# Two-layer trunk with sequence mixers and sixteen-expert routed mixture-of-experts blocks

A Trainium2 kernel in Tile, and a series of changes to it. Each change is traced through the code, then its result is given.

The kernel runs 512 tokens through two sequence mixers, each followed by a routed block of 16 experts. Float32 operands are split into a high and a low F32R half, and `mm3` accumulates three matmuls per product in PSUM. In `experts`, one-hot matmuls collect up to 128 tokens per expert, weight pieces stream through a few shared tags, experts 0 to 13 store their outputs to `self.yd`, and experts 14 and 15 stay on chip for `moe`. `overflow` is a conditional block for experts with more than 128 tokens, `gather` adds expert rows to the residual by accumulating indirect DMA, and `ln_sums` normalises the result. Semaphores come from tracked reads and writes of tiles, and each tag's slots are handed out in first-write order.

## The kernel

This version passes the check below. Parts that the changes do not touch are left out, as marked.

~~~python
from contextlib import ExitStack
import numpy as np
import concourse.bass as bass
import concourse.tile as tile
from concourse import mybir
from concourse.masks import make_identity
F32 = mybir.dt.float32
F32R = mybir.dt.float32r
BF16 = mybir.dt.bfloat16
I32 = mybir.dt.int32
AF = mybir.ActivationFunctionType
ALU = mybir.AluOpType
AX = mybir.AxisListType
PSUM = bass.MemoryType.PSUM
DRAM = bass.MemoryType.DRAM
ALPHA = 4.0 ** 0.25
EPS = 1e-5
MAGIC = 12582912.0
LOG2E = 1.4426950408889634
TWO_PI = 6.283185307179586
S5_AT = 1, 1, 2
QK_AT = 1, 3
NLAST = 2
def _f(x):
    return float(np.float32(x))
# ... lines 26 to 38 left out
class Trunk:
    def __init__(self, ctx, tc, I, out, dbg=None, stop=None):
        self.tc, self.nc, self.I, self.out = tc, tc.nc, I, out
        self.dbg = dbg or {}
        self.stop = stop
        self.piece_i = 0
# ... lines 45 to 47 left out
        def pool(name, bufs=1, **kw):
            return ctx.enter_context(tc.tile_pool(name=name, bufs=bufs, **kw))
        self.cp = pool("const")
        self.sp = pool("data")
        self.ps = pool("psum", space=PSUM)
        self.dr = pool("dram", space=DRAM)
        self.consts()
    BUFS = {"raw": 1, "raw2": 1, "wh": 2, "wl": 2, "x8": 4, "ca": 2, "s2": 9, "a": 9,
            "t": 5, "pt": 8, "xr": 4}
    def t(self, tag, shape, dtype=F32):
        self.n += 1
        return self.sp.tile(shape, dtype, tag=tag, bufs=self.BUFS[tag], name=f"{tag}_{self.n}")
    def sm(self, tag, shape, dtype=F32, bufs=2):
        self.n += 1
        return self.sp.tile(shape, dtype, tag=tag, bufs=bufs, name=f"{tag}_{self.n}")
    def p(self, tag, shape, dtype=F32):
        self.n += 1
        return self.ps.tile(shape, dtype, tag=tag, bufs=2,
                            name=f"{tag}_{self.n}")
    def D(self, name, ap):
        if name in self.dbg:
            self.nc.sync.dma_start(self.dbg[name], ap)
    def consts(self):
        nc, cp, I = self.nc, self.cp, self.I
        self.s5prm = cp.tile([128, 3, 32], F32, name="s5prm")
        nc.gpsimd.dma_start(self.s5prm, I["s5p"])
        self.ident = cp.tile([128, 128], F32, name="ident")
        make_identity(nc, self.ident)
        self.identb = cp.tile([128, 128], BF16, name="identb")
        nc.vector.tensor_copy(self.identb, self.ident)
        mf = self.t("t", [128, 128])
        nc.gpsimd.memset(mf, 0.0)
        nc.gpsimd.affine_select(mf, mf, pattern=[[-1, 128]], compare_op=ALU.is_ge,
                                fill=-1e30, base=0, channel_multiplier=1)
        self.maskqk = cp.tile([128, 128], BF16, name="maskqk")
        nc.vector.tensor_copy(self.maskqk, mf)
        mg = self.t("t", [128, 128])
        nc.gpsimd.memset(mg, 0.0)
        nc.gpsimd.affine_select(mg, mg, pattern=[[1, 128]], compare_op=ALU.is_ge,
                                fill=-1e30, base=0, channel_multiplier=-1)
        self.maskjt = cp.tile([128, 128], BF16, name="maskjt")
        nc.vector.tensor_copy(self.maskjt, mg)
        tr = self.t("t", [128, 128])
        nc.gpsimd.memset(tr, 1.0)
        nc.gpsimd.affine_select(tr, tr, pattern=[[1, 128]], compare_op=ALU.is_gt,
                                fill=0.0, base=0, channel_multiplier=-1)
        self.tri = cp.tile([128, 128], BF16, name="tri")
        nc.vector.tensor_copy(self.tri, tr)
        self.onesb = cp.tile([128, 128], BF16, name="onesb")
# ... lines 97 to 99 left out
        for i in range(2):
            for base in (-64 * i, -64 * i - 32):
                nc.gpsimd.affine_select(sl[:, i], sl[:, i], pattern=[[-1, 8]], compare_op=ALU.not_equal,
                                        fill=1.0, base=base, channel_multiplier=1)
        self.sel = cp.tile([128, 2, 8], F32R, name="sel")
        nc.vector.tensor_copy(self.sel, sl)
        self.onesr = cp.tile([128, 1], F32R, name="onesr")
        nc.vector.tensor_copy(self.onesr, self.onesb[:, 0:1])
        self.ones = cp.tile([128, 1], F32, name="ones")
        nc.gpsimd.memset(self.ones, 1.0)
        self.nhalf = cp.tile([128, 1], F32, name="nhalf")
        nc.gpsimd.memset(self.nhalf, -0.5)
        self.sgn2 = cp.tile([128, 1], F32, name="sgn2")
        nc.gpsimd.memset(self.sgn2[0:64], 1.0)
        nc.gpsimd.memset(self.sgn2[64:128], -1.0)
        self.low = cp.tile([128, 5, 4, 4], BF16, name="low")
# ... lines 116 to 118 left out
        self.eoff = cp.tile([128, 16], F32, name="eoff")
        nc.gpsimd.iota(self.eoff, pattern=[[1, 16]], base=0, channel_multiplier=0,
                       allow_small_or_imprecise_dtypes=True)
        self.rover = cp.tile([128, 4], F32, name="rover")
        nc.gpsimd.iota(self.rover, pattern=[[128, 4]], base=2048, channel_multiplier=1,
                       allow_small_or_imprecise_dtypes=True)
        self.rgap = cp.tile([128, 4], F32, name="rgap")
        nc.vector.tensor_scalar(self.rgap, self.rover, -1.0, 2560.0, op0=ALU.mult, op1=ALU.add)
        self.iota1 = cp.tile([128, 128], F32, name="iota1")
        nc.gpsimd.iota(self.iota1, pattern=[[1, 128]], base=1, channel_multiplier=0,
                       allow_small_or_imprecise_dtypes=True)
        self.yd = self.dr.tile([2561, 1024], F32, name="yd")
        self.yo = [self.dr.tile([6145, 512], F32, name=f"yo{i}") for i in range(2)]
        self.cd = self.dr.tile([8192, 16], F32, name="cd")
        self.co = self.dr.tile([8192, 16], F32, name="co")
        self.xr = [None] * 4
    def router_consts(self):
# ... lines 136 to 142 left out
        self.rw = cp.tile([128, 2, 8, 20], F32, name="rw")
        self.rs = cp.tile([128, 2, 20], F32, name="rs")
        self.rb = cp.tile([128, 2, 20], F32, name="rb")
# ... lines 146 to 157 left out
    def zero_rows(self, i):
# ... lines 159 to 169 left out
        if i < NLAST:
            nc.sync.dma_start(last[:, 2 * i:2 * i + 2, :], z[:, None, :].to_broadcast([128, 2, 512]))
    def split(self, h, l, src, scale=None, eng=None):
        nc = self.nc
        if scale is None:
            a = nc.scalar.copy(h, src)
            b = (eng or nc.vector).tensor_sub(l, src, h.bitcast(F32))
            return a, b
        else:
            nc.scalar.activation(h, src, AF.Copy, scale=scale)
            nc.vector.scalar_tensor_tensor(l, src, scale, h.bitcast(F32),
                                           op0=ALU.mult, op1=ALU.subtract)
    def prefetch(self, shape, *a, **kw):
        self.ahead.append(self.load_piece(shape, *a, fresh=True, **kw))
    def load_piece(self, shape, htag="wh", ltag="wl", rtag="raw", eng=None, fresh=False, chunks=None, at=None, deps=None):
        nc = self.nc
        if self.ahead and not fresh:
            return self.ahead.pop(0)
        src = self.I["w"][self.piece_i if at is None else at]
        self.piece_i += at is None
        if rtag == "a":
            n = shape[1] // 2
            raws = [self.t("a", [128, 1024]) for _ in range(2)]
            for i, raw in enumerate(raws):
                nc.sync.dma_start(raw, src[:, i * 1024:(i + 1) * 1024])
            h = self.t(htag, shape, F32R)
            l = self.t(ltag, shape, F32R)
            for i, raw in enumerate(raws):
                cs = np.s_[:, i * n:(i + 1) * n, :]
                self.split(h[cs], l[cs], raw.rearrange("p (a b) -> p a b", a=n), eng=eng)
            return h, l
        raw = self.t(rtag, [128, 2048])
        h = self.t(htag, shape, F32R)
        l = self.t(ltag, shape, F32R)
        rv = raw.rearrange("p (a b) -> p a b", a=shape[1])
        if chunks is None:
            nc.sync.dma_start(raw, src)
            for ins, d in zip(self.split(h, l, rv, eng=eng), deps or ()):
                if d is not None:
                    self.after(ins, [d])
        else:
            sv = src.rearrange("p (a b) -> p a b", a=shape[1])
            n = shape[1] // 4
            for c in range(4):
                cs = np.s_[:, c * n:(c + 1) * n, :]
                nc.sync.dma_start(rv[cs], sv[cs])
                chunks(c)
                self.split(h[cs], l[cs], rv[cs])
        return h, l
    def mm3(self, ps, a, b, first, last, ai, bi):
        nc = self.nc
        aH, aL = a
        bH, bL = b
        nc.tensor.matmul(ps, lhsT=aH[ai], rhs=bH[bi], start=first, stop=False)
        nc.tensor.matmul(ps, lhsT=aH[ai], rhs=bL[bi], start=False, stop=False)
        nc.tensor.matmul(ps, lhsT=aL[ai], rhs=bH[bi], start=False, stop=last)
    def load_ln(self, i):
        nc = self.nc
        g = self.t("a", [128, 1024])
        nc.sync.dma_start(g, self.I["ln"][2 * i:2 * i + 1, :].to_broadcast([128, 1024]))
        b = self.t("a", [128, 1024])
        nc.sync.dma_start(b, self.I["ln"][2 * i + 1:2 * i + 2, :].to_broadcast([128, 1024]))
        return g, b
    def rstd(self, ve):
        rs = self.sm("lnrs", [128, 1])
        self.last_pow = self.nc.gpsimd.tensor_tensor(rs, ve, self.nhalf, op=ALU.pow)
        return rs
    def ln_stats(self, y):
        V = self.nc.vector
        st = self.sm("lnst", [128, 2, 6])
        for i in range(2):
            V.bn_stats(st[:, i, :], y[:, i * 512:(i + 1) * 512])
        mv = self.sm("lnmv", [128, 2])
        V.bn_aggr(mv, st)
        ve = self.sm("lnve", [128, 1])
        V.tensor_scalar(ve, mv[:, 1:2], EPS, None, op0=ALU.add)
        return mv[:, 0:1], self.rstd(ve)
    def ln_apply(self, y, gb, mu, rs):
        V = self.nc.vector
        g, b = gb
        V.scalar_tensor_tensor(y, y, mu, g, op0=ALU.subtract, op1=ALU.mult)
        V.scalar_tensor_tensor(y, y, rs, b, op0=ALU.mult, op1=ALU.add)
    def ln_sums(self, y, s, gb):
        nc = self.nc
        V = nc.vector
        g, b = gb
        mu = self.sm("lnmu", [128, 1], bufs=4)
        V.tensor_scalar(mu, s[:, 0:1], s[:, 1:2], -1.0 / 1024, op0=ALU.add, op1=ALU.mult)
        yield
        q = self.sm("lns", [128, 1], bufs=4)
        junk = self.t("t", [128, 1024], BF16)
        self.last_act = nc.scalar.activation(junk, y, AF.Square, bias=mu, accum_out=q)
        V.scalar_tensor_tensor(y, y, mu, g, op0=ALU.add, op1=ALU.mult)
        ve = self.sm("lnve", [128, 1])
        V.tensor_scalar(ve, q, 1.0 / 1024, EPS / ALPHA ** 2, op0=ALU.mult, op1=ALU.add)
        rs = self.rstd(ve)
        yield
        self.last_ln = V.scalar_tensor_tensor(y, y, rs, b, op0=ALU.mult, op1=ALU.add)
        yield
    def proj_T(self, w, cols, x):
        ps = self.p("pj", [128, 512])
        for k in range(8):
            self.mm3(ps, w, (x[k // 4][0], x[k // 4][1]), k == 0, k == 7,
                     np.s_[:, k, cols], np.s_[:, k % 4, :])
        return ps
    def proj_tok(self, x, evac, eng=None):
        w = self.load_piece([128, 8, 256], eng=eng)
        for tp in range(2):
            ps = self.p("pj", [128, 2, 256])
            for i in range(2):
                tb = 2 * tp + i
# ... lines 281 to 283 left out
            evac(tp, ps)
            yield
    def gate_rows(self, w, x, m):
        ps = self.p("sm", [m, 512])
        for k in range(8):
            self.mm3(ps, w, x[k // 4], k == 0, k == 7, np.s_[:, k, :], np.s_[:, k % 4, :])
        return ps
    def small_w(self, name, m):
        nc = self.nc
        raw = self.t("t", [128, 8 * 40])
        nc.sync.dma_start(raw[:, :8 * m], self.I[name])
        h = self.t("pt", [128, 8, 40], F32R)
        l = self.t("pt", [128, 8, 40], F32R)
        self.split(h[:, :, :m], l[:, :, :m], raw[:, :8 * m].rearrange("p (a b) -> p a b", a=8))
        return h[:, :, :m], l[:, :, :m]
# ... lines 299 to 308 left out
    def row_pair(self, src, name):
        nc = self.nc
        r = self.t("t", [128, 512], F32R)
        nc.gpsimd.memset(r.bitcast(F32), 0.0)
        nc.scalar.activation(r[0:8], src, AF.Copy, scale=-1.0)
        nc.vector.scalar_tensor_tensor(r[32:40], src, -1.0, r[0:8].bitcast(F32),
                                       op0=ALU.mult, op1=ALU.subtract)
        return r
    def mixer0(self):
# ... lines 318 to 320 left out
        def load_x(c):
            for i in (2 * c, 2 * c + 1):
                q, k = i // 4, i % 4
                nc.sync.dma_start(raw[q][:, k, :], self.I["xT"][q][:, k, :])
                sp = self.split(x[q][0][:, k, :], x[q][1][:, k, :], raw[q][:, k, :])
                if i == 0:
                    self.first_x = sp[1]
        ud = [self.dr.tile([8, 128, 64], F32, name=f"ud{b}") for b in range(4)]
# ... lines 329 to 355 left out
            def evac_v(tp, ps):
                vt = self.t("a", [128, 2, 2, 256], F32R)
                self.split(vt[:, 0], vt[:, 1], ps)
                vv.append(vt)
# ... lines 360 to 384 left out
    def fox_pair(self, pr, x, v, cneg):
# ... lines 386 to 392 left out
        for hh in range(2):
# ... lines 394 to 396 left out
            P = []
# ... lines 398 to 428 left out
    def s5_tmp(self, shape=(128, 32), dtype=F32):
        return self.sm("s5t", list(shape), dtype, bufs=11)
    def s5_exp(self, x, deps=()):
        nc, T = self.nc, self.s5_tmp
        xc = T()
# ... lines 434 to 457 left out
    def s5_params(self):
        nc, I, T, cp = self.nc, self.I, self.s5_tmp, self.cp
        V = nc.vector
# ... lines 461 to 463 left out
        def keep(n=None):
            m = 32 * (n or 1)
            at[0] += m
            v = box[:, at[0] - m:at[0]]
            return v if n is None else v.rearrange("p (a b) -> p a b", a=n)
# ... lines 469 to 487 left out
        def horner(coefs):
            q = T()
            V.tensor_scalar(q, x2, coefs[-1], None, op0=ALU.mult)
            for c in coefs[-2:0:-1]:
                V.scalar_tensor_tensor(q, q, c, x2, op0=ALU.add, op1=ALU.mult)
            return q
# ... lines 494 to 506 left out
        PR, PI = keep(9), keep(9)
# ... lines 508 to 521 left out
        ZR, ZI = keep(), keep()
# ... lines 523 to 559 left out
        CS = []
        for i in range(2):
            C_, S_ = keep(9), keep(9)
# ... lines 563 to 575 left out
    def s5_batch(self, b, ud):
        nc, I, s5 = self.nc, self.I, self.s5
        V, G = nc.vector, nc.gpsimd
        E = V if b == 0 else G
# ... lines 580 to 606 left out
        def rows(x):
            return x.rearrange("p g s c -> p g (s c)")
# ... lines 609 to 611 left out
        WT = self.t("xr", [128, 8, 128])
# ... lines 613 to 617 left out
        CP = self.t("xr", [128, 8, 8, 16])
# ... lines 619 to 623 left out
        TT = self.t("xr", [128, 8, 128])
        last = G.memset(TT, 0.0)
        for q in range(2):
# ... lines 627 to 631 left out
            KT = self.t("pt", [16, 4, 128])
# ... lines 633 to 636 left out
        U = self.t("s2", [128, 8, 64])
        nc.sync.dma_start(U, ud.rearrange("s (c g) j -> (s c) g j", g=8))
        C = self.t("s2", [128, 8, 64])
        S = self.t("s2", [128, 8, 64])
# ... lines 641 to 668 left out
        XH = self.t("s2", [128, 8, 64])
# ... lines 670 to 679 left out
        yd = self.dr.tile([8, 128, 64], F32, name=f"yd5_{b}")
# ... lines 681 to 719 left out
    def after(self, ins, deps):
        for d in deps:
            self.tc.add_manual_dep(ins.ins, d.ins.name, mybir.DependencyInfo(
                mybir.DependencyClass.NoSync, mybir.DependencyReason.DATA), reason="slot order")
    def out_proj(self, cat, xsrc, lnid, deps):
        nc = self.nc
        W = []
# ... lines 727 to 769 left out
    def route(self, tb, layer, gb, lT, mu, rs, first):
        nc = self.nc
        V = nc.vector
# ... lines 773 to 806 left out
        V.tensor_copy(selb, sel.rearrange("p a b -> p (a b)"))
        spl = self.split(xs[0], xs[1], x)
        if tb == 0:
            self.selbs, self.cm, self.xs, self.ses = [], [], [], []
            self.rows = self.sm("rrow", [128, 4, 2])
            self.pos = self.sm("rpos", [128, 4, 2], I32)
        self.selbs.append(selb)
        self.xs.append(xs)
        cnt = self.p("sm", [128, 16])
        for i in range(tb + 1):
            nc.tensor.matmul(cnt, lhsT=self.tri if i == tb else self.onesb, rhs=self.selbs[i],
                             start=i == 0, stop=i == tb)
        s16 = sel.rearrange("p a b -> p (a b)")
        cm = self.sm("rcm", [128, 16], bufs=8)
        cmi = V.scalar_tensor_tensor(cm, cnt, 1.0, s16, op0=ALU.add, op1=ALU.mult)
        self.routed = spl[0], cmi
        if tb == 3:
            self.after(spl[1], [cmi])
        self.cm.append(cm)
        v = self.sm("rv", [128, 16])
        V.scalar_tensor_tensor(v, cnt, 16.0, self.eoff, op0=ALU.mult, op1=ALU.add)
        sv = self.sm("rsv", [128, 16])
        rows = self.rows[:, tb]
        ssum = self.sm("rss", [128, 1])
# ... lines 831 to 836 left out
        V.tensor_reduce(gs, ex[:, 0, :], axis=AX.X, op=ALU.add)
        se = self.sm("rse", [128, 16], bufs=5)
        self.ses.append(se)
        es = self.sm("res", [128, 1])
        V.scalar_tensor_tensor(se, ex[:, 1:5, :].rearrange("p a b -> p (a b)"), 1.0, s16,
                               op0=ALU.mult, op1=ALU.mult, accum_out=es)
        V.tensor_tensor(es, es, gs, op=ALU.mult)
        V.reciprocal(es, es)
        V.tensor_scalar(se, se, es, 1.0 / ALPHA, op0=ALU.mult, op1=ALU.mult)
        def scatter(r, deps=False):
            ins = nc.gpsimd.indirect_dma_start(
                out=self.cd[:, :], out_offset=bass.IndirectOffsetOnAxis(ap=pos[:, r:r + 1], axis=0),
                in_=se, in_offset=None)
            if deps:
                self.after(ins, [self.last_pow])
        for r in range(2):
            if tb < 2 or tb == 2 and r == 0:
                scatter(r)
            else:
                self.later.append(lambda r=r: scatter(r, tb < 3))
        if tb == 3:
# ... lines 858 to 863 left out
    def flush(self):
        for f in self.later:
            f()
        self.later = []
    def sources(self):
        V = self.nc.vector
        T = lambda dt=F32: self.sm("rsr", [128, 4, 2], dt, bufs=4)
        rows, d, last, e = self.rows, T(), T(), T(I32)
        V.tensor_scalar(e, self.pos, 15, None, op0=ALU.bitwise_and)
        V.tensor_scalar(last, e, 15.5 - NLAST, None, op0=ALU.is_ge)
        V.scalar_tensor_tensor(last, rows, 2047.5, last, op0=ALU.is_lt, op1=ALU.mult)
        V.tensor_copy(d[:, :, 0], self.rover)
# ... lines 876 to 884 left out
        V.tensor_copy(self.src, rows)
    MOE_TAGS = (("wh", "wl"), ("x8", "x8"))
    MOE_RAW = "raw", "ca", "ca"
    def moe_piece(self, base, i, j):
        return self.load_piece([128, 2, 1024] if i % 3 == 2 else [128, 4, 512], *self.MOE_TAGS[j % 2],
                               "raw2" if j == 3 else self.MOE_RAW[(j - (j > 3)) % 3], at=base + i,
                               eng=self.nc.gpsimd if i % 3 == 2 and 2 < i < 42 else None,
                               deps=self.routed if j == 3 else (None, self.routed[1]) if j in (1, 2) else None)
    def hidden(self, gu):
        nc = self.nc
        th = self.t("t", [128, 256])
        nc.scalar.activation(th, gu[:, 0:256], AF.Tanh, scale=0.5)
        nc.vector.scalar_tensor_tensor(th, th, 1.0, gu[:, 0:256], op0=ALU.add, op1=ALU.mult)
        nc.vector.scalar_tensor_tensor(th, th, 0.5, gu[:, 256:512], op0=ALU.mult, op1=ALU.mult)
        tp = self.p("sm", [128, 2, 128])
        for k in range(2):
            nc.tensor.transpose(tp[:, k, :], th[:, k * 128:(k + 1) * 128], self.ident)
        return tp
    def tok_T(self, x):
        for q in range(2):
            tp = self.p("tp", [128, 4, 128])
            for k in range(4):
                kk = q * 4 + k
                self.nc.tensor.transpose(tp[:, k, :], x[:, kk * 128:(kk + 1) * 128], self.ident)
            yield q, tp
    def dispatch(self, cms, ks, back=None):
        nc = self.nc
        n = len(cms) * 128
        ohs = []
        for i in range(2):
            oh = self.t("t", [128, 2, n], F32R)
            for j in range(2):
                for m, c in enumerate(cms):
                    ins = nc.vector.tensor_scalar(oh[:, j, m * 128:(m + 1) * 128], self.iota1, c[2 * i + j], None,
                                                  op0=ALU.is_equal)
                    if len(self.banked) == 4:
                        self.after(ins, [self.banked[3][1]])
                ohs.append(oh[:, j, :])
        for m in range(n // 128 if back is not None else 0):
            tp = self.p("tp", [128, 512])
            for tb in range(4):
                nc.tensor.transpose(tp[:, tb * 128:(tb + 1) * 128], ohs[tb][:, m * 128:(m + 1) * 128].bitcast(F32),
                                    self.ident)
            o = self.t("pt", [128, 512], F32R)
            nc.scalar.copy(o, tp)
# ... lines 930 to 939 left out
    def dispatch_first(self):
# ... lines 941 to 948 left out
        for q in range(4):
            tp = self.p(("pj", "mm")[q % 2], [128, 2, 256])
            self.banks.append(tp)
            for k in range(2):
                cs = slice((2 * q + k) * 128, (2 * q + k + 1) * 128)
                for tb in range(3):
                    for i in range(2):
                        nc.tensor.matmul(tp[:, k, :], lhsT=self.xs[tb][i][:, cs], rhs=ohs[tb],
                                         start=k + tb + i == 0, stop=False)
                yield
    def onehots(self, oh, tb):
        for m in range(2):
            self.nc.vector.tensor_scalar(oh[:, m * 128:(m + 1) * 128], self.iota1, self.cm[tb][:, m:m + 1], None,
                                         op0=ALU.is_equal)
    def dispatch_rest(self):
        for q, tp in enumerate(self.banks):
            for k in range(2):
                cs = slice((2 * q + k) * 128, (2 * q + k + 1) * 128)
                for i in range(2):
                    self.nc.tensor.matmul(tp[:, k, :], lhsT=self.xs[3][i][:, cs], rhs=self.oh3,
                                          start=False, stop=k + i == 2)
            yield q, tp
    def pair_parts(self, p, out, back=None):
        cms = [[c[:, e:e + 1] for c in self.cm] for e in (2 * p, 2 * p + 1)]
        for q, tp in self.dispatch(cms, 2, back) if p else self.dispatch_rest():
            if p % 2:
                hl = [self.t("s2", [128, 2, 256], F32R) for _ in range(2)]
            else:
                if q % 2 == 0:
                    full = [self.t("xr", [128, 4, 256], F32R) for _ in range(2)]
                hl = [f[:, (q % 2) * 2:(q % 2) * 2 + 2, :] for f in full]
            self.banked.append(self.split(hl[0], hl[1], tp))
            for k in range(2):
                out.append((hl[0][:, k, :], hl[1][:, k, :]))
            yield
    def experts(self, layer):
        nc = self.nc
        yd = self.yd[0:2048, :].rearrange("(p e) d -> e p d", e=16)
        base = self.piece_i
        x = []
        self.banked = []
        self.onehots(self.oh3, 3)
        for _ in self.pair_parts(0, x):
            pass
        self.flush()
        self.sources()
        cb = self.sm("s5bc", [128, 256], bufs=1)
        nc.sync.dma_start(cb, self.cd[0:2048, :].rearrange("(p e) c -> p (e c)", e=16))
        back, last, gus, xs, used = [], [], {}, {0: x}, iter(range(48))
        prep = None
        def gate_up(e):
            es = slice((e % 2) * 128, (e % 2 + 1) * 128)
            gus[e] = gu = self.p("pj", [128, 512])
            for q in range(2):
                w = self.moe_piece(base, 3 * e + q, next(used))
                for k in range(4):
                    xk = xs[e // 2][q * 4 + k]
                    self.mm3(gu, xk, w, q == 0 and k == 0, q == 1 and k == 3, np.s_[:, es], np.s_[:, k, :])
        for e in range(16):
            if e % 2 == 0 and e < 14:
                xs[e // 2 + 1] = []
                prep = self.pair_parts(e // 2 + 1, xs[e // 2 + 1], back if e == 12 else None)
            if e < 15:
                gate_up(e)
            if e == 14:
                gate_up(15)
            for _ in range(2):
                next(prep, None)
            tp = self.hidden(gus.pop(e))
            hT = (self.t("pt", [128, 2, 128], F32R), self.t("pt", [128, 2, 128], F32R))
            self.split(hT[0], hT[1], tp)
            w = self.moe_piece(base, 3 * e + 2, next(used))
            c = cb[:, 17 * e:17 * e + 1]
            if e < 16 - NLAST:
                yo = self.t("a", [128, 1024])
            else:
                yo = (self.t("a", [128, 1024], F32R), self.t("a", [128, 1024], F32R))
                last.append(yo)
            for n in range(2):
                ns = np.s_[n * 512:(n + 1) * 512]
                ps = self.p("mm", [128, 512])
                for k in range(2):
                    self.mm3(ps, hT, w, k == 0, k == 1, np.s_[:, k, :], np.s_[:, k, ns])
                if e < 16 - NLAST:
                    nc.scalar.activation(yo[:, ns], ps, AF.Copy, scale=c)
                else:
                    self.split(yo[0][:, ns], yo[1][:, ns], ps, scale=c)
            if e < 16 - NLAST:
                nc.scalar.dma_start(yd[e], yo)
            if e == 1:
                self.overflow(layer, base)
            if e == 15 - NLAST:
                self.gather()
                gb = self.load_ln(2 * layer + 1)
        self.piece_i += 48
        return back, last, gb
    def gather(self):
        nc = self.nc
        for tb in range(4):
            self.xr[tb] = self.t("xr", [128, 1024])
            nc.vector.tensor_tensor(self.xr[tb], self.xs[tb][0].bitcast(F32), self.xs[tb][1].bitcast(F32), op=ALU.add)
        for r in range(2):
            for tb in range(4):
                nc.gpsimd.indirect_dma_start(
                    out=self.xr[tb], out_offset=None, in_=self.yd[:, :],
                    in_offset=bass.IndirectOffsetOnAxis(ap=self.src[:, tb, r:r + 1], axis=0),
                    compute_op=ALU.add)
    def overflow(self, layer, base):
        nc = self.nc
        yds = [y[1:6145, :].rearrange("(q p e) d -> q e p d", p=128, e=16) for y in self.yo]
        rv = nc.values_load(self.maxcnt[0:1, 0:1], min_val=0, max_val=1024)
        with self.tc.If(rv > 128):
            cs = self.dr.tile([128, 4, 16], F32, name=f"cs{layer}")
            for tb in range(4):
                nc.sync.dma_start(cs[:, tb, :], self.cm[tb])
            z = self.t("t", [128, 512])
            nc.gpsimd.memset(z, 0.0)
            for h in range(2):
                nc.sync.dma_start(self.co.rearrange("(h p a) b -> h p (a b)", h=2, p=128)[h], z)
            for tb in range(4):
                for r in range(2):
                    nc.gpsimd.indirect_dma_start(
                        out=self.co[:, :], in_=self.ses[tb], in_offset=None,
                        out_offset=bass.IndirectOffsetOnAxis(ap=self.pos[:, tb, r:r + 1], axis=0))
            cd = self.co.rearrange("(q p e) c -> q e p c", p=128, e=16)
            for r in range(1, 4):
                with self.tc.For_i(0, 16, 1) as e:
                    def chunk(q, k):
                        w = self.t("t", [128, 512])
                        nc.sync.dma_start(w, self.I["w"][bass.ds(e * 3 + (base + q), 1), :, k * 512:(k + 1) * 512]
                                          .rearrange("a p d -> (a p) d"))
                        return w
                    cc = self.sm("occ", [128, 4])
                    nc.sync.dma_start(cc, cs[:, :, bass.ds(e, 1)].rearrange("p a b -> p (a b)"))
                    cb = self.sm("ocb", [128, 1])
                    nc.sync.dma_start(cb, cd[r, bass.ds(e, 1), :, bass.ds(e, 1)].rearrange("a p c -> (a p) c"))
                    nc.vector.tensor_scalar(cc, cc, 128.0 * r, None, op0=ALU.subtract)
                    gu = self.p("sm", [128, 512])
                    for q, tp in self.dispatch([[cc[:, tb:tb + 1] for tb in range(4)]], 4):
                        xT = self.t("t", [128, 4, 128])
                        nc.vector.tensor_copy(xT, tp)
                        for k in range(4):
                            nc.tensor.matmul(gu, lhsT=xT[:, k, :], rhs=chunk(q, k),
                                             start=q == 0 and k == 0, stop=q == 1 and k == 3)
                    tp = self.hidden(gu)
                    hT = self.t("pt", [128, 2, 128])
                    nc.vector.tensor_copy(hT, tp)
                    for n in range(2):
                        ps = self.p("tp", [128, 512])
                        for k in range(2):
                            nc.tensor.matmul(ps, lhsT=hT[:, k, :], rhs=chunk(2, 2 * k + n), start=k == 0, stop=k == 1)
                        yo = self.t("t", [128, 512])
                        nc.vector.tensor_scalar(yo, ps, cb, None, op0=ALU.mult)
                        nc.sync.dma_start(yds[n][r - 1, bass.ds(e, 1)].rearrange("a p d -> (a p) d"), yo)
            src = self.sm("osrc", [128, 4, 2], I32, bufs=1)
            nc.vector.tensor_scalar(src, self.pos, 2047, 0, op0=ALU.subtract, op1=ALU.max)
            own = self.yd[2048:2560, :].rearrange("(a p) d -> a p d", p=128)
            for tb in range(4):
                for n in range(2):
                    ys = []
                    for r in range(2):
                        ys.append(self.t("t", [128, 512]))
                        nc.gpsimd.indirect_dma_start(
                            out=ys[r], out_offset=None, in_=self.yo[n][:, :],
                            in_offset=bass.IndirectOffsetOnAxis(ap=src[:, tb, r:r + 1], axis=0))
                    nc.vector.tensor_tensor(ys[0], ys[0], ys[1], op=ALU.add)
                    nc.sync.dma_start(own[tb][:, n * 512:(n + 1) * 512], ys[0])
    def moe(self, layer, done):
        nc = self.nc
        back, last, gb = self.experts(layer)
        ln = []
        for tb in range(6):
            if tb < 4:
                x = self.xr[tb]
                s = self.sm("lnsm", [128, 2], bufs=4)
                for n in range(2):
                    ns = np.s_[n * 512:(n + 1) * 512]
                    ps = self.p("pj" if n == 0 else "mm", [128, 512])
                    for i in range(NLAST):
                        for j in range(2):
                            nc.tensor.matmul(ps, lhsT=back[i][:, tb * 128:(tb + 1) * 128], rhs=last[i][j][:, ns],
                                             start=i + j == 0, stop=i == NLAST - 1 and j == 1)
                    nc.vector.scalar_tensor_tensor(x[:, ns], ps, 1.0, x[:, ns], op0=ALU.mult, op1=ALU.add,
                                                   accum_out=s[:, n:n + 1])
                ln.append(self.ln_sums(x, s, gb))
                next(ln[tb])
            if 0 < tb < 5:
                next(ln[tb - 1])
            if tb > 1:
                next(ln[tb - 2])
                if tb == 2 and layer == 0:
                    self.prefetch([128, 8, 256], deps=(self.last_act, self.last_ln))
                done(tb - 2, self.xr[tb - 2])
    def x_parts(self):
        self.x = [(self.t("x8", [128, 4, 512], F32R), self.t("x8", [128, 4, 512], F32R)) for _ in range(2)]
    def x_T(self, tb, x):
        if tb == 0:
            self.x_parts()
        for q, tp in self.tok_T(x):
            qs = np.s_[:, :, tb * 128:(tb + 1) * 128]
            self.split(self.x[q][0][qs], self.x[q][1][qs], tp)
    def mlstm_gates(self, x):
        nc = self.nc
        V = nc.vector
        w = self.small_w("ifw", 40)
        ps = self.gate_rows(w, x, 40)
        bias = self.sm("gb1", [8, 2], bufs=1)
        nc.sync.dma_start(bias[:, 0:1], self.I["ib"])
        nc.sync.dma_start(bias[:, 1:2], self.I["fb1"])
        z = self.t("t", [8, 512])
        V.tensor_scalar(z, ps[32:40], bias[:, 1:2], None, op0=ALU.add)
        lf = self.log_sigmoid(z)
        Fc = self.t("t", [8, 512])
        V.tensor_tensor_scan(Fc, self.ones[0:8].to_broadcast([8, 512]), lf, 0.0, op0=ALU.mult, op1=ALU.add)
        a = self.t("t", [8, 512])
        V.scalar_tensor_tensor(a, ps[0:8], bias[:, 0:1], Fc, op0=ALU.add, op1=ALU.subtract)
        Gm = self.t("t", [8, 512])
        V.tensor_tensor_scan(Gm, a, a, 0.0, op0=ALU.max, op1=ALU.max)
        self.ng = self.t("s2", [128, 512], F32R)
        nc.gpsimd.memset(self.ng.bitcast(F32), 0.0)
        for src, p in ((Gm, 0), (Fc, 64)):
            if p:
                V.tensor_tensor(Fc, Fc, Gm, op=ALU.add)
            nc.scalar.activation(self.ng[p:p + 8], src, AF.Copy, scale=-1.0)
            V.scalar_tensor_tensor(self.ng[p + 32:p + 40], src, -1.0, self.ng[p:p + 8].bitcast(F32),
                                   op0=ALU.mult, op1=ALU.subtract)
        yield
        tp = self.p("tp", [128, 4, 8])
        for tb in range(4):
            nc.tensor.transpose(tp[:, tb, :], a[:, tb * 128:(tb + 1) * 128], self.ident[0:8, 0:8])
        self.acol = self.sm("acol", [128, 4, 8], bufs=1)
        nc.scalar.copy(self.acol, tp)
    def conv_silu(self, ps, i):
        nc = self.nc
        V = nc.vector
        y = self.t("t", [128, 512])
        nc.scalar.activation(y, ps, AF.Identity, scale=self.cw[:, i, 3:4], bias=self.cb[:, i:i + 1])
        for d in (1, 2, 3):
            V.scalar_tensor_tensor(y[:, d:], ps[:, :512 - d], self.cw[:, i, 3 - d:4 - d], y[:, d:],
                                   op0=ALU.mult, op1=ALU.add)
        th = self.t("t", [128, 512])
        nc.scalar.activation(th, y, AF.Tanh, scale=0.5)
        V.scalar_tensor_tensor(y, th, 1.0, y, op0=ALU.add, op1=ALU.mult)
        o = self.t("a", [128, 2, 512], F32R)
        self.split(o[:, 0, :], o[:, 1, :], y)
        return o
    def mixer1(self):
# ... lines 1196 to 1202 left out
        cb = []
        vs, ths, qk = {}, {}, {}
        def load_v(pr):
            vs[pr] = v = []
            def evac_v(tp, ps):
                vt = self.t("a", [128, 2, 2, 256], F32R)
                self.split(vt[:, 0], vt[:, 1], ps)
                v.append(vt)
            return self.proj_tok(x, evac_v, nc.gpsimd)
        def load_o(pr):
            w = self.load_piece([128, 8, 256], eng=nc.gpsimd, deps=(self.last_act, self.last_pow) if pr == 0 else None)
            ths[pr] = self.t("a", [128, 2, 512])
            for hh in range(2):
                nc.scalar.activation(ths[pr][:, hh, :], self.proj_T(w, np.s_[hh * 128:(hh + 1) * 128], x),
                                     AF.Tanh, scale=0.5)
                yield
        def load_qk(h):
            w = self.load_piece([128, 8, 256], eng=nc.gpsimd)
            qk[h] = []
            for i in range(2):
                qk[h].append(self.conv_silu(self.proj_T(w, np.s_[i * 128:(i + 1) * 128], x), 8 * i + h))
                yield
        list(load_v(0))
        gates = self.mlstm_gates(x)
        next(gates)
        list(load_o(0))
        list(load_qk(0))
        next(gates, None)
        for h in range(8):
            W = []
            fill = load_qk(h + 1) if h < 7 else iter(())
            for i in self.mlstm_scores(h, *qk.pop(h), W):
                if i in QK_AT:
                    next(fill, None)
            if h == 6:
                next(o3)
            if h < 4:
                dst = (self.ca[0][:, h, :], self.ca[1][:, h, :])
            else:
                dst = (self.t("s2", [128, 512], F32R), self.t("s2", [128, 512], F32R))
                cb.append(dst)
            if h in (0, 2, 4):
                list(load_v(h // 2 + 1))
            elif h in (1, 3):
                list(load_o(h // 2 + 1))
            elif h == 5:
                o3 = load_o(3)
                next(o3)
            self.mlstm_out(h, W, vs[h // 2], ths[h // 2], dst)
        self.D("hT", self.ca[0].bitcast(F32))
        self.out_proj([self.ca, cb], None, 2, [])
    def mlstm_scores(self, h, q, k, W):
        nc = self.nc
        V = nc.vector
        selh = self.sel[:, 0, h:h + 1].to_broadcast([128, 128])
        parts = [(self.t("pt", [128, 512], F32R), self.t("pt", [128, 512], F32R)) for _ in range(3)]
        for jb in range(4):
            lo = jb * 128
            js = slice(lo, lo + 128)
            sc = self.p("mm", [128, 512])
            self.mm3(sc[:, lo:], (k[:, 0, js], k[:, 1, js]), (q[:, 0, :], q[:, 1, :]), True, True,
                     np.s_[:, :], np.s_[:, lo:])
            dg = self.p("sm", [128, 512])
            nc.tensor.matmul(dg[:, lo:], lhsT=selh, rhs=self.ng[:, lo:], start=True, stop=False)
            nc.tensor.matmul(dg[:, js], lhsT=self.identb, rhs=self.maskjt, start=False, stop=True)
            D = self.t("t", [128, 512])
            nc.scalar.activation(D[:, lo:], dg[:, lo:], AF.Exp, bias=self.acol[:, jb, h:h + 1])
# ... lines 1270 to 1274 left out
            W.append(w_)
            yield jb
    def mlstm_out(self, h, W, v, th, dst):
        nc = self.nc
        V = nc.vector
        hs = np.s_[h % 2 * 128:(h % 2 + 1) * 128]
        em = self.p("sm", [128, 512])
        nc.tensor.matmul(em, lhsT=self.sel[:, 1, h:h + 1].to_broadcast([128, 128]), rhs=self.ng, start=True, stop=True)
        r = self.t("t", [128, 512])
        nc.scalar.activation(r, em, AF.Exp)
        num = self.p("tp", [128, 512])
        for jb in range(4):
            lo = jb * 128
            vv = v[jb // 2][:, :, jb % 2, hs]
            self.mm3(num[:, lo:], (vv[:, 0], vv[:, 1]), W[jb], jb == 0, jb == 3, np.s_[:, :], np.s_[:, :])
        den = self.p("tp", [128, 512])
        for jb in range(4):
            for i in range(2):
                nc.tensor.matmul(den[:, jb * 128:], lhsT=self.onesr.to_broadcast([128, 128]), rhs=W[jb][i],
                                 start=jb + i == 0, stop=jb + i == 4)
        V.scalar_tensor_tensor(r, den, -1.0, r, op0=ALU.mult, op1=ALU.max)
        V.tensor_tensor(r, r, den, op=ALU.max)
        V.reciprocal(r, r)
        V.scalar_tensor_tensor(r, th[:, h % 2, :], 1.0, r, op0=ALU.add, op1=ALU.mult)
        V.tensor_tensor(r, r, num, op=ALU.mult)
        self.split(dst[0], dst[1], r, scale=0.5)
# ... lines 1301 to 1311 left out
        def store(tb, x):
            for n in range(2):
                ns = np.s_[n * 512:(n + 1) * 512]
                self.nc.sync.dma_start(self.out[tb * 128:(tb + 1) * 128, ns], x[:, ns])
        self.moe(1, store)
def make_body(tc, I, out, dbg=None, stop=None):
    with ExitStack() as ctx:
        T = Trunk(ctx, tc, I, out, dbg, stop)
        T.run()
def pack(inp):
    A = lambda n: np.asarray(inp[n])
    C = np.ascontiguousarray
    def kt(w, n):
        return w.reshape(n, 128, -1).transpose(1, 0, 2).reshape(128, 2048)
    P = []
    ew, ow = A("even_w_in")[0], A("odd_w_in")[0]
    def wout(w):
        for j in range(4):
            P.append(kt(w[j * 256:(j + 1) * 256], 2))
# ... lines 1331 to 1335 left out
    def moe(l):
        for e in range(16):
            gu = np.concatenate([A("moe_w_gate")[l, e], A("moe_w_up")[l, e]], axis=1)
            P.append(kt(gu[:512], 4))
            P.append(kt(gu[512:], 4))
            P.append(kt(A("moe_w_down")[l, e], 2))
# ... lines 1342 to 1349 left out
    moe(0)
    def vo(base, pr):
        P.append(kt(ow[:, base + pr * 256:base + (pr + 1) * 256], 8))
    def qk(h):
        P.append(kt(np.concatenate([ow[:, h * 128:(h + 1) * 128], ow[:, 1024 + h * 128:1024 + (h + 1) * 128]], 1), 8))
# ... lines 1355 to 1363 left out
    def cols(w, n):
        return w.reshape(8, 128, n).transpose(1, 0, 2).reshape(128, 8 * n)
# ... lines 1366 to 1394 left out
def kernel(**inputs):
# ... lines 1396 to 1399 left out
    I = {k: nc.dram_tensor("in_" + k, v.shape, F32, kind="ExternalInput").ap() for k, v in arrays.items()}
    out = nc.dram_tensor("out_0", (1, 512, 1024), F32, kind="ExternalOutput").ap()
# ... lines 1402 to 1406 left out
~~~

## The check

Each version is built for the chip and then run in the instruction-level simulator with its race detector on. The run must end, and the outputs must be finite and agree with the reference within bounds. A version can fail by a data race (a PSUM bank conflict among them), a semaphore race, a deadlock, NaN or inf, wrong values, a read of memory that it has not written, or a refusal by the build. The simulator fills memory that was never written with NaN and refuses most reads of bytes that still belong to an earlier tile. Tile gives a tile its slot at its first write; tiles of one tag take their slots in the order in which the code first writes them, while other ready work may be reordered; a deadlock over slots is found when the kernel is built.

## Change 1, to the kernel above

This one passes the check and is taken as given; some later changes start from it.

~~~diff
--- before.py
+++ after.py
@@ -888,7 +888,7 @@
     def moe_piece(self, base, i, j):
         return self.load_piece([128, 2, 1024] if i % 3 == 2 else [128, 4, 512], *self.MOE_TAGS[j % 2],
                                "raw2" if j == 3 else self.MOE_RAW[(j - (j > 3)) % 3], at=base + i,
-                               eng=self.nc.gpsimd if i % 3 == 2 and 2 < i < 42 else None,
+                               eng=self.nc.gpsimd if i % 3 == 2 and 2 < i < 42 or i in (42, 45) else None,
                                deps=self.routed if j == 3 else (None, self.routed[1]) if j in (1, 2) else None)
     def hidden(self, gu):
         nc = self.nc
@@ -988,6 +988,7 @@
         x = []
         self.banked = []
         self.onehots(self.oh3, 3)
+        self.overflow(layer, base)
         for _ in self.pair_parts(0, x):
             pass
         self.flush()
@@ -1035,8 +1036,6 @@
                     self.split(yo[0][:, ns], yo[1][:, ns], ps, scale=c)
             if e < 16 - NLAST:
                 nc.scalar.dma_start(yd[e], yo)
-            if e == 1:
-                self.overflow(layer, base)
             if e == 15 - NLAST:
                 self.gather()
                 gb = self.load_ln(2 * layer + 1)
~~~

## Change 2, on top of change 1

~~~diff
--- before.py
+++ after.py
@@ -888,7 +888,7 @@
     def moe_piece(self, base, i, j):
         return self.load_piece([128, 2, 1024] if i % 3 == 2 else [128, 4, 512], *self.MOE_TAGS[j % 2],
                                "raw2" if j == 3 else self.MOE_RAW[(j - (j > 3)) % 3], at=base + i,
-                               eng=self.nc.gpsimd if i % 3 == 2 and 2 < i < 42 or i in (42, 45) else None,
+                               eng=self.nc.gpsimd if i % 3 == 2 and 2 < i < 42 else None,
                                deps=self.routed if j == 3 else (None, self.routed[1]) if j in (1, 2) else None)
     def hidden(self, gu):
         nc = self.nc
@@ -1042,16 +1042,14 @@
         self.piece_i += 48
         return back, last, gb
     def gather(self):
-        nc = self.nc
-        for tb in range(4):
-            self.xr[tb] = self.t("xr", [128, 1024])
-            nc.vector.tensor_tensor(self.xr[tb], self.xs[tb][0].bitcast(F32), self.xs[tb][1].bitcast(F32), op=ALU.add)
         for r in range(2):
             for tb in range(4):
-                nc.gpsimd.indirect_dma_start(
+                if r == 0:
+                    self.xr[tb] = self.t("xr", [128, 1024])
+                self.nc.gpsimd.indirect_dma_start(
                     out=self.xr[tb], out_offset=None, in_=self.yd[:, :],
                     in_offset=bass.IndirectOffsetOnAxis(ap=self.src[:, tb, r:r + 1], axis=0),
-                    compute_op=ALU.add)
+                    **(dict(compute_op=ALU.add) if r else {}))
     def overflow(self, layer, base):
         nc = self.nc
         yds = [y[1:6145, :].rearrange("(q p e) d -> q e p d", p=128, e=16) for y in self.yo]
~~~

The change returns the low-half split of pieces 42 and 45 to VectorE, and makes `gather` fill `self.xr[tb]` with a plain indirect load for `r == 0` in place of the sum of the two `self.xs[tb]` halves. Two things are to be checked: whether each `self.xr[tb]` is fully written before the accumulating load for `r == 1`, and whether the residual in `self.xs` reaches the layer norm's input.

`gather` allocates one "xr" tile of [128, 1024] per `tb`. For `r == 0` the indirect load now carries no `compute_op`, so it overwrites all 128 partitions and 1024 columns with the `self.yd` rows that `self.src[:, tb, 0:1]` names. The `r == 1` load adds into the same tile, and the tracked dependency on that tile makes it wait for the first load to complete. Each `self.xr[tb]` is therefore fully written before the addition.

After the two loads, `x` in `moe` is the sum of two rows of `self.yd`. The only further term is `ps`, the product of `back[i]` and `last[i][j]`, which carries experts 14 and 15. The removed `tensor_tensor` over `self.xs[tb][0]` and `self.xs[tb][1]` was what put the residual into `x`, and from there the path runs straight through `ln_sums` to `done`.

So `ln_sums` normalises y / ALPHA where residual + y / ALPHA is required. Normalisation removes a common scale but cannot restore a missing addend. Every token of both layers is finite and wrong.

Verdict: it gives wrong values.

Result: the version gave wrong values.

~~~text
output 0 (1, 512, 1024): relative error 1.415e+00 (under 2e-2 is asked for); farthest at (0, 440, 878): -4.054765701293945 for 2.7306392192840576
~~~

## Change 3, to the kernel above

~~~diff
--- before.py
+++ after.py
@@ -891,14 +891,18 @@
                                eng=self.nc.gpsimd if i % 3 == 2 and 2 < i < 42 else None,
                                deps=self.routed if j == 3 else (None, self.routed[1]) if j in (1, 2) else None)
     def hidden(self, gu):
+        return self.hidden_T(self.hidden_act(gu))
+    def hidden_act(self, gu):
         nc = self.nc
         th = self.t("t", [128, 256])
         nc.scalar.activation(th, gu[:, 0:256], AF.Tanh, scale=0.5)
         nc.vector.scalar_tensor_tensor(th, th, 1.0, gu[:, 0:256], op0=ALU.add, op1=ALU.mult)
         nc.vector.scalar_tensor_tensor(th, th, 0.5, gu[:, 256:512], op0=ALU.mult, op1=ALU.mult)
+        return th
+    def hidden_T(self, th):
         tp = self.p("sm", [128, 2, 128])
         for k in range(2):
-            nc.tensor.transpose(tp[:, k, :], th[:, k * 128:(k + 1) * 128], self.ident)
+            self.nc.tensor.transpose(tp[:, k, :], th[:, k * 128:(k + 1) * 128], self.ident)
         return tp
     def tok_T(self, x):
         for q in range(2):
@@ -1012,11 +1016,12 @@
                 gate_up(e)
             if e == 14:
                 gate_up(15)
-            for _ in range(2):
-                next(prep, None)
-            tp = self.hidden(gus.pop(e))
+            th = self.hidden_act(gus.pop(e))
+            next(prep, None)
+            tp = self.hidden_T(th)
             hT = (self.t("pt", [128, 2, 128], F32R), self.t("pt", [128, 2, 128], F32R))
             self.split(hT[0], hT[1], tp)
+            next(prep, None)
             w = self.moe_piece(base, 3 * e + 2, next(used))
             c = cb[:, 17 * e:17 * e + 1]
             if e < 16 - NLAST:
@@ -1035,7 +1040,7 @@
                     self.split(yo[0][:, ns], yo[1][:, ns], ps, scale=c)
             if e < 16 - NLAST:
                 nc.scalar.dma_start(yd[e], yo)
-            if e == 1:
+            if e == 0:
                 self.overflow(layer, base)
             if e == 15 - NLAST:
                 self.gather()
~~~

The change splits `hidden` into `hidden_act` and `hidden_T`, places one `next(prep, None)` between them and one after the `hT` split, and calls `overflow` after expert 0 instead of expert 1. Two things are to be checked: whether `th` keeps its "t" slot until `hidden_T` has read it, and whether "t" has enough slots for `overflow` alongside the one-hots that `pair_parts(1, ...)` still needs.

`hidden_act` writes `th`, and the two transposes in `hidden_T` are its last readers. Between them, at an even `e` below 14, `next(prep, None)` writes two one-hot tiles `oh` of tag "t". That is three of five slots, and the one-hots do not wait for `hidden_T`; `th` keeps its slot until both transposes have read it.

At `e == 0`, `prep` is `pair_parts(1, ...)`, which has four parts, and two `next` calls trace `q` 0 and 1. The parts for `q` 2 and 3 are traced at `e == 1` and read the same two one-hots. `overflow` now stands between them. Its `tc.If` is scheduled as one unit, and its body holds two one-hots of its own, `xT` and a `chunk` tile together: at least four "t" slots, with 5 - 2 = 3 free.

The block waits for the pair's two one-hots. They wait for the matmuls of `q` 2 and 3. Those write PSUM tiles yielded by `dispatch`, and the body's own `dispatch` call comes earlier in the code, so first-write order puts them behind the block. The circle is closed.

Verdict: it deadlocks.

Result: the version deadlocked.

~~~text
DeadlockException: Deadlock detected!
Tile t_737_3498 (needed by I-3492, BassTileConditionalBlock from kernel.py::1065) is waiting for a slot of tag 't' of pool 'data' (bufs=5); only 2 of that tag's slots are held (by t_720_3395, t_721_3400), but this control-flow block can't start until as many are free as its body uses.
Tile x8_887_4287 (needed by I-4290, InstTensorCopy from kernel.py::175) is waiting for a slot of tag 'x8' of pool 'data' (bufs=4); all of that tag's slots are held by x8_857_4140, x8_858_4141, x8_867_4183, x8_868_4184.
Tile ca_907_4398 (needed by I-4401, InstDMACopy from kernel.py::206) is waiting for a slot of tag 'ca' of pool 'data' (bufs=2); all of that tag's slots are held by ca_886_4286, ca_900_4373.
[cut]
~~~

## Change 4, on top of change 1

~~~diff
--- before.py
+++ after.py
@@ -888,7 +888,7 @@
     def moe_piece(self, base, i, j):
         return self.load_piece([128, 2, 1024] if i % 3 == 2 else [128, 4, 512], *self.MOE_TAGS[j % 2],
                                "raw2" if j == 3 else self.MOE_RAW[(j - (j > 3)) % 3], at=base + i,
-                               eng=self.nc.gpsimd if i % 3 == 2 and 2 < i < 42 or i in (42, 45) else None,
+                               eng=self.nc.gpsimd if i % 3 == 2 and 2 < i < 42 else None,
                                deps=self.routed if j == 3 else (None, self.routed[1]) if j in (1, 2) else None)
     def hidden(self, gu):
         nc = self.nc
~~~

The change returns the low-half split of pieces 42 and 45, the first gate pieces of experts 14 and 15, from GpSimd to VectorE. Two things are to be checked: whether VectorE's in-order queue can reach those two splits without waiting on a slot that its own later work frees, and whether the raw, `h` and `l` tiles of these pieces are still released in first-write order.

`next(used)` hands 42 to piece 42 and 44 to piece 45, so both use "wh", "wl" and the raw tag "ca". Each split is `nc.scalar.copy` into `h`, then `tensor_sub` into `l`. "wl" has two slots: the `l` of `j` 42 follows that of `j` 38, the down weights of expert 12, and the `l` of `j` 44 follows that of `j` 40, a gate piece of expert 13. The matmuls that free both slots are traced before `gate_up(14)`. The VectorE work feeding them, `hidden(12)`, the `hT` split of expert 12 and the splits of pair 6 and of pieces 39 and 40, is traced earlier too. VectorE reaches each `tensor_sub` with every awaited release behind it in code order.

The "ca" users run `j` 39, 41, 42, 44, so with two slots 42 follows 39 and 44 follows 41. A raw tile's last reader is its own split, traced in the same `load_piece` call. "wh" follows the chain of "wl". The `eng` argument alters neither the order of first writes nor the set of readers, and the subtraction has the same operands.

Verdict: it passes the check.

Result: the version passed the check.

## Change 5, on top of change 1

~~~diff
--- before.py
+++ after.py
@@ -71,10 +71,13 @@
         nc, cp, I = self.nc, self.cp, self.I
         self.s5prm = cp.tile([128, 3, 32], F32, name="s5prm")
         nc.gpsimd.dma_start(self.s5prm, I["s5p"])
-        self.ident = cp.tile([128, 128], F32, name="ident")
-        make_identity(nc, self.ident)
+        self.identr = cp.tile([128, 128], F32R, name="ident")
+        self.ident = self.identr.bitcast(F32)
+        idf = self.t("t", [128, 128])
+        make_identity(nc, idf)
+        nc.vector.tensor_copy(self.identr, idf)
         self.identb = cp.tile([128, 128], BF16, name="identb")
-        nc.vector.tensor_copy(self.identb, self.ident)
+        nc.vector.tensor_copy(self.identb, idf)
         mf = self.t("t", [128, 128])
         nc.gpsimd.memset(mf, 0.0)
         nc.gpsimd.affine_select(mf, mf, pattern=[[-1, 128]], compare_op=ALU.is_ge,
@@ -1042,16 +1045,14 @@
         self.piece_i += 48
         return back, last, gb
     def gather(self):
-        nc = self.nc
-        for tb in range(4):
-            self.xr[tb] = self.t("xr", [128, 1024])
-            nc.vector.tensor_tensor(self.xr[tb], self.xs[tb][0].bitcast(F32), self.xs[tb][1].bitcast(F32), op=ALU.add)
         for r in range(2):
             for tb in range(4):
-                nc.gpsimd.indirect_dma_start(
+                if r == 0:
+                    self.xr[tb] = self.t("xr", [128, 1024])
+                self.nc.gpsimd.indirect_dma_start(
                     out=self.xr[tb], out_offset=None, in_=self.yd[:, :],
                     in_offset=bass.IndirectOffsetOnAxis(ap=self.src[:, tb, r:r + 1], axis=0),
-                    compute_op=ALU.add)
+                    **(dict(compute_op=ALU.add) if r else {}))
     def overflow(self, layer, base):
         nc = self.nc
         yds = [y[1:6145, :].rearrange("(q p e) d -> q e p d", p=128, e=16) for y in self.yo]
@@ -1126,7 +1127,7 @@
                     for i in range(NLAST):
                         for j in range(2):
                             nc.tensor.matmul(ps, lhsT=back[i][:, tb * 128:(tb + 1) * 128], rhs=last[i][j][:, ns],
-                                             start=i + j == 0, stop=i == NLAST - 1 and j == 1)
+                                             start=False, stop=i == NLAST - 1 and j == 1)
                     nc.vector.scalar_tensor_tensor(x[:, ns], ps, 1.0, x[:, ns], op0=ALU.mult, op1=ALU.add,
                                                    accum_out=s[:, n:n + 1])
                 ln.append(self.ln_sums(x, s, gb))
~~~

The change builds the identity through F32R `identr`, makes `gather`'s `r == 0` load a plain write in place of the `self.xs` sum, and passes `start=False` to every `back`/`last` matmul in `moe`. Two things are to be checked: whether the residual in `self.xs` reaches `x` before `ln_sums`, and whether each `ps` group begins with cleared written-bits, so that no earlier tile's data is added.

`gather` now fills `self.xr[tb]` with a plain load and one accumulating load from `self.yd`. The matmuls in `moe` multiply only `back[i]` by `last[i][j]`, and `identr` serves only as the storage behind `self.ident`. The residual in `self.xs` never reaches `x`, so `ln_sums` would normalise the wrong sum. That fault shows only when the finished outputs are compared.

For `tb == 0`, `n == 0`, `ps` is a "pj" tile. The tag has two slots, last held by the `gu` tiles of experts 14 and 15. Expert 14's is freed first, after `hidden` has read it, and `ps` takes its bank. `gate_up` had written all 128 partitions and 512 columns there, so every written-bit is set. The Trainium skill's page on PSUM says that a matmul with the start flag clears those bits, that one without it adds where the bit is set, and that VectorE and ScalarE writes leave the bits alone.

All four matmuls of the group pass `start=False`. The first one therefore accumulates, which reads bytes that still belong to expert 14's `gu`, and the simulator refuses that read before any output exists. A chip would silently add the old gate and up sums.

Verdict: it reads memory that it has not written, or goes out of bounds.

Result: the version read memory that it had not written, or went out of bounds.

~~~text
RuntimeError: Attempt to read data for psum tensor pj_1186_5776 (id: 264) accessed memory that's potentially conflicting with
  - pj_1149_5627 (line 65, 
~~~

## Change 6, on top of change 1

~~~diff
--- before.py
+++ after.py
@@ -261,7 +261,7 @@
         self.last_act = nc.scalar.activation(junk, y, AF.Square, bias=mu, accum_out=q)
         V.scalar_tensor_tensor(y, y, mu, g, op0=ALU.add, op1=ALU.mult)
         ve = self.sm("lnve", [128, 1])
-        V.tensor_scalar(ve, q, 1.0 / 1024, EPS / ALPHA ** 2, op0=ALU.mult, op1=ALU.add)
+        V.tensor_scalar(ve, q, 1.0 / 1024, EPS, op0=ALU.mult, op1=ALU.add)
         rs = self.rstd(ve)
         yield
         self.last_ln = V.scalar_tensor_tensor(y, y, rs, b, op0=ALU.mult, op1=ALU.add)
@@ -842,7 +842,7 @@
                                op0=ALU.mult, op1=ALU.mult, accum_out=es)
         V.tensor_tensor(es, es, gs, op=ALU.mult)
         V.reciprocal(es, es)
-        V.tensor_scalar(se, se, es, 1.0 / ALPHA, op0=ALU.mult, op1=ALU.mult)
+        V.tensor_scalar(se, se, es, None, op0=ALU.mult)
         def scatter(r, deps=False):
             ins = nc.gpsimd.indirect_dma_start(
                 out=self.cd[:, :], out_offset=bass.IndirectOffsetOnAxis(ap=pos[:, r:r + 1], axis=0),
@@ -891,14 +891,18 @@
                                eng=self.nc.gpsimd if i % 3 == 2 and 2 < i < 42 or i in (42, 45) else None,
                                deps=self.routed if j == 3 else (None, self.routed[1]) if j in (1, 2) else None)
     def hidden(self, gu):
+        return self.hidden_T(self.hidden_act(gu))
+    def hidden_act(self, gu):
         nc = self.nc
         th = self.t("t", [128, 256])
         nc.scalar.activation(th, gu[:, 0:256], AF.Tanh, scale=0.5)
         nc.vector.scalar_tensor_tensor(th, th, 1.0, gu[:, 0:256], op0=ALU.add, op1=ALU.mult)
         nc.vector.scalar_tensor_tensor(th, th, 0.5, gu[:, 256:512], op0=ALU.mult, op1=ALU.mult)
+        return th
+    def hidden_T(self, th):
         tp = self.p("sm", [128, 2, 128])
         for k in range(2):
-            nc.tensor.transpose(tp[:, k, :], th[:, k * 128:(k + 1) * 128], self.ident)
+            self.nc.tensor.transpose(tp[:, k, :], th[:, k * 128:(k + 1) * 128], self.ident)
         return tp
     def tok_T(self, x):
         for q in range(2):
@@ -1013,11 +1017,12 @@
                 gate_up(e)
             if e == 14:
                 gate_up(15)
-            for _ in range(2):
-                next(prep, None)
-            tp = self.hidden(gus.pop(e))
+            th = self.hidden_act(gus.pop(e))
+            next(prep, None)
+            tp = self.hidden_T(th)
             hT = (self.t("pt", [128, 2, 128], F32R), self.t("pt", [128, 2, 128], F32R))
             self.split(hT[0], hT[1], tp)
+            next(prep, None)
             w = self.moe_piece(base, 3 * e + 2, next(used))
             c = cb[:, 17 * e:17 * e + 1]
             if e < 16 - NLAST:
@@ -1045,7 +1050,9 @@
         nc = self.nc
         for tb in range(4):
             self.xr[tb] = self.t("xr", [128, 1024])
-            nc.vector.tensor_tensor(self.xr[tb], self.xs[tb][0].bitcast(F32), self.xs[tb][1].bitcast(F32), op=ALU.add)
+            nc.scalar.activation(self.xr[tb], self.xs[tb][0].bitcast(F32), AF.Copy, scale=ALPHA)
+            nc.vector.scalar_tensor_tensor(self.xr[tb], self.xs[tb][1].bitcast(F32), ALPHA, self.xr[tb],
+                                           op0=ALU.mult, op1=ALU.add)
         for r in range(2):
             for tb in range(4):
                 nc.gpsimd.indirect_dma_start(
~~~

The change multiplies the residual by `ALPHA` in `gather`, drops `1.0 / ALPHA` from `se`, uses plain `EPS` in `ln_sums`, and puts one `next(prep, None)` between `hidden_act` and `hidden_T`. Two things are to be checked: whether residual, gate weights and epsilon share one scale wherever `ln_sums` is used, and whether `th` keeps its "t" slot across that `next` without a slot cycle.

`gather` writes `ALPHA` times `self.xs[tb][0]` on ScalarE, then VectorE adds `ALPHA` times `self.xs[tb][1]` in place, so `self.xr[tb]` is `ALPHA` times the residual before the accumulating loads. `se` without `1.0 / ALPHA` feeds `self.cd`, from which `c` scales all 16 experts, and `self.co`, from which `overflow` takes its `cb`. Every expert term grows by `ALPHA` as well. In `moe`, its only caller in the lines printed, `ln_sums` thus sees `ALPHA` times the old `x`: its variance is doubled, since `ALPHA ** 2` is 2, and `EPS` is twice `EPS / ALPHA ** 2`. The normalised value is the same.

`hidden_act` writes `th`, and `hidden_T` reads it one `next(prep, None)` later. At an even `e` below 14 that `next` writes two one-hots of tag "t", giving three live tiles in five slots. At an odd `e` below 14 it continues with one-hots already written, and from 14 on it does nothing. Its split outputs go to "s2" or "xr" tiles whose former holders were last read by a `gate_up` traced earlier or, for pair 1, by work traced before `experts`. Nothing in that part needs `th` or the transposes, so no wait points forward, and `th` is held until read.

Verdict: it passes the check.

Result: the version passed the check.

## Change 7, on top of change 1

~~~diff
--- before.py
+++ after.py
@@ -205,8 +205,7 @@
         if chunks is None:
             nc.sync.dma_start(raw, src)
             for ins, d in zip(self.split(h, l, rv, eng=eng), deps or ()):
-                if d is not None:
-                    self.after(ins, [d])
+                self.after(ins, [d])
         else:
             sv = src.rearrange("p (a b) -> p a b", a=shape[1])
             n = shape[1] // 4
@@ -261,7 +260,7 @@
         self.last_act = nc.scalar.activation(junk, y, AF.Square, bias=mu, accum_out=q)
         V.scalar_tensor_tensor(y, y, mu, g, op0=ALU.add, op1=ALU.mult)
         ve = self.sm("lnve", [128, 1])
-        V.tensor_scalar(ve, q, 1.0 / 1024, EPS / ALPHA ** 2, op0=ALU.mult, op1=ALU.add)
+        V.tensor_scalar(ve, q, 1.0 / 1024, EPS, op0=ALU.mult, op1=ALU.add)
         rs = self.rstd(ve)
         yield
         self.last_ln = V.scalar_tensor_tensor(y, y, rs, b, op0=ALU.mult, op1=ALU.add)
@@ -820,8 +819,6 @@
         cm = self.sm("rcm", [128, 16], bufs=8)
         cmi = V.scalar_tensor_tensor(cm, cnt, 1.0, s16, op0=ALU.add, op1=ALU.mult)
         self.routed = spl[0], cmi
-        if tb == 3:
-            self.after(spl[1], [cmi])
         self.cm.append(cm)
         v = self.sm("rv", [128, 16])
         V.scalar_tensor_tensor(v, cnt, 16.0, self.eoff, op0=ALU.mult, op1=ALU.add)
@@ -842,7 +839,7 @@
                                op0=ALU.mult, op1=ALU.mult, accum_out=es)
         V.tensor_tensor(es, es, gs, op=ALU.mult)
         V.reciprocal(es, es)
-        V.tensor_scalar(se, se, es, 1.0 / ALPHA, op0=ALU.mult, op1=ALU.mult)
+        V.tensor_scalar(se, se, es, None, op0=ALU.mult)
         def scatter(r, deps=False):
             ins = nc.gpsimd.indirect_dma_start(
                 out=self.cd[:, :], out_offset=bass.IndirectOffsetOnAxis(ap=pos[:, r:r + 1], axis=0),
@@ -888,8 +885,8 @@
     def moe_piece(self, base, i, j):
         return self.load_piece([128, 2, 1024] if i % 3 == 2 else [128, 4, 512], *self.MOE_TAGS[j % 2],
                                "raw2" if j == 3 else self.MOE_RAW[(j - (j > 3)) % 3], at=base + i,
-                               eng=self.nc.gpsimd if i % 3 == 2 and 2 < i < 42 or i in (42, 45) else None,
-                               deps=self.routed if j == 3 else (None, self.routed[1]) if j in (1, 2) else None)
+                               eng=self.nc.gpsimd if i % 3 == 2 and i < 42 or i in (42, 45) else None,
+                               deps=self.routed if j == 3 else None)
     def hidden(self, gu):
         nc = self.nc
         th = self.t("t", [128, 256])
@@ -1045,7 +1042,9 @@
         nc = self.nc
         for tb in range(4):
             self.xr[tb] = self.t("xr", [128, 1024])
-            nc.vector.tensor_tensor(self.xr[tb], self.xs[tb][0].bitcast(F32), self.xs[tb][1].bitcast(F32), op=ALU.add)
+            nc.scalar.activation(self.xr[tb], self.xs[tb][0].bitcast(F32), AF.Copy, scale=ALPHA)
+            nc.vector.scalar_tensor_tensor(self.xr[tb], self.xs[tb][1].bitcast(F32), ALPHA, self.xr[tb],
+                                           op0=ALU.mult, op1=ALU.add)
         for r in range(2):
             for tb in range(4):
                 nc.gpsimd.indirect_dma_start(
~~~

The change moves the `ALPHA` factor from `se` and epsilon to the residual in `gather`, gives piece 2's low-half split to GpSimd, and drops the ordering edges at `tb == 3` and for `j` 1 and 2. Two things are to be checked: whether residual, gate weights and epsilon in `ln_sums` share one scale, and whether the splits and `route` remain free of a slot deadlock without those edges.

`gather` builds `self.xr[tb]` as `ALPHA` times `self.xs[tb][0]` on ScalarE plus `ALPHA` times `self.xs[tb][1]` on VectorE. `se` loses `1.0 / ALPHA` and reaches the main experts through `self.cd` and `overflow` through `self.co`, so every expert term grows by `ALPHA` too. In `moe`, the only caller of `ln_sums` in the lines printed, the whole of `x` is scaled by `ALPHA` and its variance by `ALPHA ** 2`, which is 2. `EPS` is likewise twice `EPS / ALPHA ** 2`, so the three share one scale.

The dropped edges are of class `NoSync` and carry no data. The one at `tb == 3` held `spl[1]` behind `cmi`, which is traced later, so code order needs no such wait. Pieces 0 and 2 fill the two slots each of "wh" and "wl", pieces 1 and 3 the four of "x8", and the raws of 1 and 2 the two of "ca". Piece 4 reuses the slots of piece 0, freed by `gate_up(0)`, earlier in the code. Piece 2's `tensor_sub` reads and writes SBUF only, so GpSimd can run it. `j == 3` still passes two instructions, and so do `prefetch` and `load_o`, so no call in the lines printed gives `after` a `None`.

Verdict: it passes the check.

Result: the version passed the check.

## Change 8, on top of change 7

~~~diff
--- before.py
+++ after.py
@@ -1170,7 +1170,6 @@
             nc.scalar.activation(self.ng[p:p + 8], src, AF.Copy, scale=-1.0)
             V.scalar_tensor_tensor(self.ng[p + 32:p + 40], src, -1.0, self.ng[p:p + 8].bitcast(F32),
                                    op0=ALU.mult, op1=ALU.subtract)
-        yield
         tp = self.p("tp", [128, 4, 8])
         for tb in range(4):
             nc.tensor.transpose(tp[:, tb, :], a[:, tb * 128:(tb + 1) * 128], self.ident[0:8, 0:8])
@@ -1221,11 +1220,9 @@
                 qk[h].append(self.conv_silu(self.proj_T(w, np.s_[i * 128:(i + 1) * 128], x), 8 * i + h))
                 yield
         list(load_v(0))
-        gates = self.mlstm_gates(x)
-        next(gates)
+        self.mlstm_gates(x)
         list(load_o(0))
         list(load_qk(0))
-        next(gates, None)
         for h in range(8):
             W = []
             fill = load_qk(h + 1) if h < 7 else iter(())
@@ -1239,6 +1236,7 @@
             else:
                 dst = (self.t("s2", [128, 512], F32R), self.t("s2", [128, 512], F32R))
                 cb.append(dst)
+            self.mlstm_out(h, W, vs[h // 2], ths[h // 2], dst)
             if h in (0, 2, 4):
                 list(load_v(h // 2 + 1))
             elif h in (1, 3):
~~~

The change makes `mlstm_gates` a plain function that runs whole before `load_o(0)`, and adds a `mlstm_out` call before the `load_v` and `load_o` calls in the head loop, with the later call kept. Two things are to be checked: whether `self.acol` and `self.ng` are complete, with no slot deadlock, in the new order, and whether `dst` holds the head's correct result after both calls, with `W`, `vs` and `ths` live throughout.

`mlstm_gates` loses its only `yield`, so the plain call runs to its end. It fills `self.ng` by one memset and the rows at 0, 32, 64 and 96. Then four transposes put `a` into one "tp" tile, and `nc.scalar.copy` fills `self.acol`. `mlstm_scores`, the first reader, is traced in the later head loop. `a` gives back its "t" slot before `load_o(0)` and `load_qk(0)`, and `small_w` loads its own weights, so the piece order stays v, o, qk.

`mlstm_out` reads `W`, `v`, `th` and `self.ng`, and writes only `r`, `em`, `num`, `den` and `dst`. No input is altered, so the second call computes the same `r` and rewrites both halves of `dst` with the same values. `vs` and `ths` for a head are loaded before the loop or at earlier heads, and `next(o3)` at `h == 6`, which fills the half of `ths[3]` that head 7 reads, precedes the new call.

`num` and `den` fill both "tp" slots, and the first call's last reads of them precede the second call. The kept call sets the end of life of `W`, and neither call writes an "a" or "pt" tile, so the order of first writes in those tags is unchanged. In "s2", `self.ng` and eight `dst` tiles use nine of nine slots.

Verdict: it passes the check.

Result: the version passed the check.

## Change 9, on top of change 4

~~~diff
--- before.py
+++ after.py
@@ -71,10 +71,13 @@
         nc, cp, I = self.nc, self.cp, self.I
         self.s5prm = cp.tile([128, 3, 32], F32, name="s5prm")
         nc.gpsimd.dma_start(self.s5prm, I["s5p"])
-        self.ident = cp.tile([128, 128], F32, name="ident")
-        make_identity(nc, self.ident)
+        self.identr = cp.tile([128, 128], F32R, name="ident")
+        self.ident = self.identr.bitcast(F32)
+        idf = self.t("t", [128, 128])
+        make_identity(nc, idf)
+        nc.vector.tensor_copy(self.identr, idf)
         self.identb = cp.tile([128, 128], BF16, name="identb")
-        nc.vector.tensor_copy(self.identb, self.ident)
+        nc.vector.tensor_copy(self.identb, idf)
         mf = self.t("t", [128, 128])
         nc.gpsimd.memset(mf, 0.0)
         nc.gpsimd.affine_select(mf, mf, pattern=[[-1, 128]], compare_op=ALU.is_ge,
~~~

The change builds the identity in a "t" tile `idf`, copies it on VectorE into the F32R tile `identr` and into `identb`, and makes `self.ident` an F32 bitcast of `identr`. Two things are to be checked: whether every use of `self.ident`, including `self.ident[0:8, 0:8]`, works on the bitcast and is ordered after the copy, and whether `idf` fits among the "t" slots of `consts`.

`self.ident` is now a view of `identr`. F32R and F32 both take four bytes, so the bitcast keeps the [128, 128] shape, and `self.ident[0:8, 0:8]` names the same 8 by 8 corner. The VectorE copy carries only 0.0 and 1.0, which it preserves exactly. The transposes in `hidden`, `tok_T`, `dispatch` and `mlstm_gates` read that view. It belongs to the one tile that `nc.vector.tensor_copy(self.identr, idf)` writes in the "const" pool, so the tracked write-then-read dependency puts every transpose after the copy.

`idf` is a "t" tile written by `make_identity`. Its two readers are the copies into `identr` and `identb`, both traced before the first write of `mf`. Neither copy waits for any later tile. After `idf` come `mf`, `mg`, `tr` and `sl`, each finished by GpSimd and then read by one VectorE copy before the next is started. Even if all five were alive together they would hold five of the five slots. In code order each is dead before its successor, so `idf` gets a slot and gives it back without holding up the others.

Verdict: it passes the check.

Result: the version passed the check.
